# A change to a kernel

A Trainium2 kernel in raw Bass. Each change is traced through the code before it is run; then its result is given, and at the end why.

## The inputs

From the reference program:

~~~python
D_MODEL = 1024
BATCH = 1
SEQ = 512
DEPTH = 1
HEAD_DIM = 64
NSA_HEADS = 8
NSA_KV_GROUPS = 2
NSA_GROUP = NSA_HEADS // NSA_KV_GROUPS
NSA_WIDTH = NSA_HEADS * HEAD_DIM
NSA_KV_WIDTH = NSA_KV_GROUPS * HEAD_DIM
CMP_BLOCK = 32
CMP_STRIDE = 16
CMP_SPAN = CMP_BLOCK // CMP_STRIDE
CMP_HIDDEN = 256
SLC_BLOCK = 64
SLC_RATIO = SLC_BLOCK // CMP_STRIDE
SLC_TOPK = 16
OVERLAP_W = (1, 2, 2, 2, 1)
WINDOW = 512
WIN_QBLOCK = 128
REL_BUCKETS = 32
REL_MAX_DIST = 128
RWKV_HEADS = 8
RWKV_WIDTH = RWKV_HEADS * HEAD_DIM
LORA_W = 64
LORA_A = 64
LORA_G = 128
GN_EPS = 64e-5
D_FF = 2816
CONV_WIDTH = 3
RMS_EPS = 1e-6
NEG_INF = -1e30
FORCE = 1e9
RWKV_SIZES = (RWKV_WIDTH, RWKV_WIDTH, RWKV_WIDTH, LORA_W, LORA_A, LORA_G)
RWKV_IN_WIDTH = sum(RWKV_SIZES)
RWKV_SPLITS = tuple(np.cumsum(RWKV_SIZES)[:-1].tolist())
IN_WIDTH = sum(IN_SIZES)
IN_SPLITS = tuple(np.cumsum(IN_SIZES)[:-1].tolist())
A_HEADS = 8
A_HEAD_DIM = 64
A_WIDTH = A_HEADS * A_HEAD_DIM
IDX_HEADS = 8
B_HEADS = 4
def setup_inputs(seed=0):
    out = dict(first_inputs(seed))
    for name, value in second_inputs(seed + 1).items():
        if name != "x":
            out[name + "_2"] = value
    return out
def setup_inputs(seed=0):
    import zlib
    import numpy as np
    out = dict(_drawn_inputs(seed))
    spreads = {}
    factors = {'q_norm_g': 2.877,
     'cmp_pe_k': 3.638,
     'rwkv_w2': 3.032,
     'rwkv_ln_b': 5.189,
     'norm1_g_2': 3.024,
     'q_norm_g_2': 8.0,
     'k_norm_g_2': 8.0,
     'gla_out_norm_g_2': 6.266,
     'norm2_g_2': 3.37,
     'b_router_group_2': 8.0,
     'b_router_expert_2': 12.098}
    for name, (base, spread) in spreads.items():
        noise = np.random.default_rng([zlib.crc32(name.encode()), seed]).standard_normal(out[name].shape)
        drawn = base * np.exp(spread * noise) if base else spread * noise
        out[name] = jnp.asarray(drawn.astype(out[name].dtype))
    for name, factor in factors.items():
        out[name] = (out[name] * factor).astype(out[name].dtype)
    return out
~~~

## The kernel

This version passes the check below. Parts that the changes do not touch are left out, as marked.

~~~python
import math
from contextlib import ExitStack
import numpy as np
import concourse.bass as bass
from concourse import mybir
F32 = mybir.dt.float32
F32R = mybir.dt.float32r
BF16 = mybir.dt.bfloat16
I32 = mybir.dt.int32
U32 = mybir.dt.uint32
ALU = mybir.AluOpType
ACT = mybir.ActivationFunctionType
AX = mybir.AxisListType.X
P = 128
S, D = 512, 1024
TT = S // P
KD = D // P
# ... lines 18 to 20 left out
DH, NH, NG, NR = 64, 8, 2, 4
KVW = NG * DH
CB, CS, CHID = 32, 16, 256
# ... lines 24 to 49 left out
XG, XE, NE, DE = 4, 8, 32, 256
NTILE = 2 * S // P + NE - 1
def t5_bucket(n):
    large = 16 + (np.log(np.maximum(n, 1).astype(np.float32) / np.float32(16)) / np.float32(math.log(8))
                  * np.float32(16)).astype(np.int32)
    return np.where(n < 16, n, np.minimum(large, 31))
def level_mask(m):
    i = np.arange(P)
    return ((i[:, None] // (2 * m) == i[None, :] // (2 * m))
            & (i[:, None] // m % 2 == 1) & (i[None, :] // m % 2 == 0)).astype(np.float32)
def constants():
    i = np.arange(P)
    parts = {}
    parts["ident"] = np.eye(P)
    parts["ones64"] = (i[:, None] // 64 == i[None, :] // 64) * 1.0
    parts["allones"] = np.ones((P, P))
# ... lines 66 to 79 stand in the diff
    parts["gn_eps"] = np.full((P, 1), GN_EPS)
    parts["ln_back"] = np.full((P, 1), 0.5 * LN_SHIFT * math.log(2.0))
    where, at = {}, 0
    for k, v in parts.items():
        where[k] = (at, at + v.shape[1])
        at += v.shape[1]
    return np.concatenate(list(parts.values()), 1).astype(np.float32), where
def distance_tables():
    def one_hot(n):
        t = np.zeros((33, n.size), np.float32)
        t[t5_bucket(np.maximum(n, 0)), np.arange(n.size)] = n >= 0
        t[32] = np.where(n < 0, np.float32(NEG), 0)
        return t
    return np.concatenate([one_hot(np.arange(1024) - 511), one_hot(np.arange(640) - 127)], 1)
class Lane:
    def __init__(self, sem, one_at_a_time=False):
        self.sem, self.count, self.queue, self.seen = sem, 0, [], {}
        self.one_at_a_time = one_at_a_time
    def wait(self, *tokens):
        for t in tokens:
            if t is None:
                continue
            if isinstance(t, list):
                self.wait(*t)
                continue
            sem, value = t
            if self.seen.get(id(sem), 0) < value:
                self.seen[id(sem)] = value
                self.queue.append(lambda eng, s=sem, v=value: eng.wait_ge(s, v))
    def do(self, make, *after, signal=True):
        self.wait(*after)
        if self.one_at_a_time:
            self.wait(self.last())
# ... lines 113 to 116 left out
        self.queue.append(lambda eng, m=make, s=self.sem: m(eng).then_inc(s, 1))
        return (self.sem, self.count)
    def last(self):
        return (self.sem, self.count) if self.count else None
# ... lines 121 to 123 left out
class Channel:
    def __init__(self, sem):
        self.sem, self.count = sem, 0
    def dma(self, lane, out, in_, *after, slow=False):
        lane.wait(*after)
        self.count += 16
        lane.queue.append(lambda eng, s=self.sem: eng.dma_start(
            out, in_, allow_slow_non_contiguous=slow).then_inc(s, 16))
        return (self.sem, self.count)
class Slot:
    def __init__(self, t, channel=None):
        self.t, self.channel, self.free = t, channel, []
class Ring:
    def __init__(self, slots):
        self.slots, self.n = slots, 0
    def take(self):
        s = self.slots[self.n % len(self.slots)]
        self.n += 1
        return s
class Core:
    def __init__(self, nc, ctx, w):
        self.nc, self.ctx, self.w = nc, ctx, w
        self.names = {}
        self.pe, self.act, self.dve, self.pool, self.sp = (
            Lane(self.sem(f"done_{n}"), one_at_a_time=(n == "pool")) for n in ("pe", "act", "dve", "pool", "sp"))
        self.stores, self.deferred, self.side = [], [], []
        self.more_channel = self.channel("in_w_more")
# ... lines 151 to 153 left out
    def sem(self, name):
        name = self.fresh("sem " + name).replace("sem ", "")
        return self.ctx.enter_context(self.nc.semaphore(name))
    def channel(self, name):
        return Channel(self.sem(name))
    def sb(self, ctx, name, shape, dt=F32):
        name = self.fresh(name)
        return ctx.enter_context(self.nc.sbuf_tensor(name, shape, dt))
    def ring(self, ctx, name, n, shape, dt=F32, channels=False):
        return Ring([Slot(self.sb(ctx, f"{name}{i}", shape, dt),
                          self.channel(f"in_{name}{i}") if channels else None) for i in range(n)])
    def mm(self, out, lhsT, rhs, *after, start=True, stop=True, signal=True, loose=False):
        return self.pe.do(lambda e: e.matmul(out, lhsT, rhs, start=start, stop=stop, skip_group_check=loose),
                          *after, signal=signal)
    def tr(self, out, in_, *after, signal=True):
        n = in_.shape[0]
        return self.pe.do(lambda e: e.transpose(out, in_, self.c("ident")[0:n, 0:n]), *after, signal=signal)
    def a(self, out, in_, func, *after, bias=None, scale=None, accum=None):
        kw = {k: v for k, v in (("bias", bias), ("scale", scale), ("accum_out", accum)) if v is not None}
        return self.act.do(lambda e: e.activation(out, in_, func, **kw), *after)
    def tt(self, out, x, y, op, *after, lane=None):
        return (lane or self.dve).do(lambda e: e.tensor_tensor(out, x, y, op), *after)
    def ts(self, out, x, s1, op0, *after, s2=None, op1=None, lane=None):
        if op1 is None:
            return (lane or self.dve).do(lambda e: e.tensor_scalar(out, x, s1, None, op0), *after)
        return (lane or self.dve).do(lambda e: e.tensor_scalar(out, x, s1, s2, op0, op1), *after)
    def stt(self, out, x, s, y, op0, op1, *after):
        return self.dve.do(lambda e: e.scalar_tensor_tensor(out=out, in0=x, scalar=s, in1=y, op0=op0, op1=op1),
                           *after)
    def cp(self, out, x, *after, lane=None):
        return (lane or self.dve).do(lambda e: e.tensor_copy(out, x), *after)
# ... lines 185 to 188 left out
    def zero(self, out, *after, lane=None, value=0.0):
        return (lane or self.pool).do(lambda e: e.memset(out, value), *after)
    def c(self, name):
        lo, hi = self.where[name]
        return self.consts[:, lo:hi]
    def store(self, out, in_, *after, lane=None, channel=None):
        ch = channel or self.channel(f"store{len(self.stores)}")
        t = ch.dma(lane or self.sp, out, in_, *after)
        self.stores.append(t)
        return t
    def meet(self):
        self.flush()
        tokens = [x.last() for x in (self.pe, self.act, self.dve, self.pool)]
        for lane in (self.pe, self.act, self.dve, self.pool):
            lane.wait([t for t in tokens if t])
        self.met = tokens
# ... lines 205 to 207 left out
    def more_weights(self, ctx):
        s = Slot(self.sb(ctx, "w_more", [P, 8 * 512]), self.more_channel)
        s.free = [t for t in self.met if t]
        ring, base = self.wring, list(self.wring.slots)
        at = ring.n % len(base)
        self.wring = Ring(base[at:] + base[:at] + [s])
        ctx.callback(self.fewer_weights)
    def fewer_weights(self):
        ring = self.wring
        at = ring.n % 4
        order = ring.slots[at:] + ring.slots[:at]
        self.wring = Ring([s for s in order if s.channel is not self.more_channel])
# ... lines 220 to 222 left out
        slot.free = []
        return t
    def weights(self, src, at, n, ktiles=KD):
# ... lines 226 to 246 left out
    def project(self, bank, out, lhs, rhs, n, *after):
        for k in range(n):
            t = self.mm(out, lhs(k), rhs(k), *((bank.free,) + after if k == 0 else ()),
                        start=(k == 0), stop=(k == n - 1), signal=(k == n - 1))
        bank.free = []
        self.flush()
        return t
# ... lines 254 to 265 left out
        self.mm(out, lhsT[0], rhs[1], start=False, stop=False, signal=False)
        return self.mm(out, lhsT[1], rhs[0], start=False, stop=stop, signal=signal)
# ... lines 268 to 271 left out
        bank.free = []
        self.flush()
        return t
    def norm_to_fm(self, ctx, name, x, gain, gain_ready, ready, hT, hT_free, keep=None):
        junk = self.ring(ctx, f"{name}_h", 2, [P, D])
        st = self.sb(ctx, f"{name}_st", [P, 4 * TT])
        done = []
        for t in range(TT):
# ... lines 280 to 289 left out
            for half in range(2):
# ... lines 291 to 295 left out
                src = b.t[:, :].rearrange("p (k n) -> p k n", k=4)
                at = (slice(None), slice(half * 4, half * 4 + 4), slice(t * P, (t + 1) * P))
# ... lines 298 to 303 left out
    def to_fm(self, o, o_ready, oT):
        for f in range(4):
            b = self.banks.take()
            for t in range(TT):
                m = self.tr(b.t[:, t * P:(t + 1) * P], o[:, t, f * P:(f + 1) * P], o_ready[t], b.free,
                            signal=(t == TT - 1))
# ... lines 310 to 316 left out
        bank.free = [k0]
# ... lines 318 to 329 left out
        ch = self.channel(f"{name}_relb")
# ... lines 331 to 339 left out
        dram = self.nc.dram_tensor(f"{name}_dram", (NH, 640), F32, kind="Internal").ap()
# ... lines 341 to 344 left out
        sc, pr, pt = (self.ring(ctx, f"{name}_{x}", 3, [P, S]) for x in ("s", "p", "t"))
# ... lines 346 to 348 left out
        probs, turned, outs, sums = {}, {}, {}, {}
# ... lines 350 to 406 left out
def spread(ap, m, axis=2):
    shape = list(ap.shape)
    return ap.unsqueeze(axis).broadcast_to(shape[:axis] + [m] + shape[axis:])
def reversed_(ap):
    (pstep, p), (step, n) = ap.ap
    return bass.AP(tensor=ap.tensor, offset=ap.offset + step * (n - 1), ap=[[pstep, p], [-step, n]])
def nsa(K, outer, hT, ready, oT, spare):
# ... lines 414 to 416 left out
    ctx = ExitStack()
# ... lines 418 to 443 left out
    src = w_in.rearrange("(k p) n -> p k n", p=P)
# ... lines 445 to 452 left out
    s.free = [m]
# ... lines 454 to 459 left out
        b.free = [e]
# ... lines 461 to 470 left out
        b.free = [e]
        return m, e
    m, vs_ready = values(vs, v, 3 * P)
    s.free = [m]
# ... lines 475 to 489 left out
    s.free = [m]
    gate_ready = K.a(gate[:, :, :], b.t[:, 0:96].rearrange("p (t n) -> p t n", t=TT), ACT.Sigmoid, m)
    b.free = [gate_ready]
    NB = NG * NC
    hid = K.sb(ctx, "cmp_hid", [P, 5, 4, NB])
# ... lines 495 to 498 left out
    b.free = []
    pe_ready = K.cp(peT[:, :, :], b.t[:, 0:32].rearrange("p (j m) -> p j m", j=2), m)
    b.free = [pe_ready]
# ... lines 502 to 515 left out
        s.free = [m]
# ... lines 517 to 537 left out
    b.free = [vc_ready]
# ... lines 539 to 547 left out
        b.free = [k]
# ... lines 549 to 553 left out
    o_ready, soft, turned = {}, {}, {}
# ... lines 555 to 585 left out
        s.free, b.free = [m, k], [e]
        turned[i] = (t2, e, k)
# ... lines 588 to 598 left out
        t2.free = [m]
# ... lines 600 to 625 left out
def rwkv(K, ctx, hT, ready, oT):
# ... lines 627 to 635 left out
    for j, name in enumerate(names):
        src = w[name].rearrange("(k two) d -> k (two d)", two=2) if name == "rwkv_r_k" else \
# ... lines 638 to 646 left out
    b.free = [vec_ready]
# ... lines 648 to 650 left out
        s.free = [K.zero(s.t[:, 0:1])]
# ... lines 652 to 655 left out
    K.banks, side_banks = Ring(all_banks.slots[0:6]), Ring(all_banks.slots[6:8])
    def mixed(v, at, got, muc, out, out_free=None):
# ... lines 658 to 664 left out
        b.free = [e]
        k = mix(K, s.t, d.t[:, :], mu[:, muc:muc + 1], out, [e, d.free, vec_ready], out_free)
        s.free = d.free = [k]
# ... lines 668 to 671 left out
    s.free = [m]
# ... lines 673 to 688 left out
    parts = [lent.t[:, q * S:(q + 1) * S].rearrange("p (x t) -> p x t", x=4) for q in range(8)]
    all_slots = K.wring
    K.wring = Ring([s for s in all_slots.slots if s is not lent])
# ... lines 692 to 698 left out
    def project(f, free):
        s = K.wring.take()
        v = s.t[:, 0:8 * 384].rearrange("p (k n) -> p k n", k=KD)
        got = K.load(s, [(v[:, :, j * P:(j + 1) * P], w_in.rearrange("(k p) n -> p k n", p=P)[:, :, at + f * P:at + (f + 1) * P])
                         for j, at in enumerate((COL_R, COL_K, COL_V))])
        m, r_ready = yield from mixed(v, 0, got, f, rT, free)
        m, k_ready = yield from mixed(v, P, got, 4 + f, kT, free)
        m, v_ready = yield from mixed(v, 2 * P, got, 8 + f, vT, free)
        s.free = [m]
        tokens[f].update(rkv=(r_ready, k_ready, v_ready))
# ... lines 709 to 713 left out
        free = [lane.last() for lane in (K.pe, K.act, K.dve)]
# ... lines 715 to 718 left out
        b.free = [k]
# ... lines 720 to 724 left out
        b.free = [a_ready]
# ... lines 726 to 729 left out
        b.free = [g_ready]
# ... lines 731 to 746 left out
        b.free, t1.free = [k], [m]
# ... lines 748 to 751 left out
        t2.free = [kk_ready]
# ... lines 753 to 756 left out
        t1.free = [kp_ready]
# ... lines 758 to 765 left out
        t1.free = [bt_ready]
# ... lines 767 to 772 left out
        t1.free = [m]
        bv_ready = K.tt(bv, b.t[:, :], vT, ALU.mult, m, v_ready)
        b.free = [bv_ready]
# ... lines 776 to 779 left out
        for dst, src, r0 in ((Kt, kt[:, :, :], kt_ready), (Bt, bt[:, :, :], bt_ready), (Vt, v4(vT), v_ready)):
# ... lines 781 to 787 left out
        places_free.append([lane.last() for lane in (K.pe, K.act, K.dve)])
        tokens[f].update(ra=ra_ready, kt=kt_ready, bt=bt_ready, tm=tm_ready, zs=zs_ready, bv=bv_ready, g=g_ready)
    def norm(f, y_ready, done):
# ... lines 791 to 795 left out
        s1, s2, s3, s4 = (yst[:, f, j, :] for j in range(4))
# ... lines 797 to 801 left out
        t1.free = [k]
# ... lines 803 to 808 left out
        for n in range(TT):
            m = K.tr(b.t[:, n * P:(n + 1) * P], y[:, 2 * n:2 * n + 2, :].rearrange("p h d -> p (h d)"), k, b.free,
                     signal=(n == TT - 1))
        t1 = tmp.take()
        k = K.ts(t1.t[:, :], b.t[:, :], lng[:, f:f + 1], ALU.mult, m, t1.free, s2=lnb[:, f:f + 1], op1=ALU.add)
        b.free = [k]
        k = K.tt(t1.t[:, :], t1.t[:, :], bv, ALU.add, k, bv_ready)
        k = K.tt(oT[:, f, :], t1.t[:, :], gT, ALU.mult, k, g_ready)
        t1.free = [k]
        outs.append(k)
    outs, tokens, places_free = [], [{} for _ in range(4)], []
# ... lines 820 to 822 left out
    for f in range(4):
        now, own = kept[f % 2], tokens[f]
# ... lines 825 to 827 left out
        free = [lane.last() for lane in (K.pe, K.act, K.dve, K.pool)]
        am_ready = {}
        for u in range(8):
            hh, n = divmod(u, TT)
            hp = slice(hh * DH, (hh + 1) * DH)
            b = K.banks.take()
            K.mm(b.t[:, 0:256].rearrange("p (x t) -> p x t", x=2), kt[hp, n, :], ra[hp, n, :, :], b.free, kt_ready, ra_ready, signal=False)
            m = K.mm(b.t[:, 256:512].rearrange("p (x t) -> p x t", x=2), bt[hp, n, :], ra[hp, n, :, :], bt_ready)
            k = K.dve.do(lambda e, u=u, b=b: e.copy_predicated(
                AM[:, u, :, :], c("mask_rw").bitcast(I32).rearrange("p (x t) -> p x t", x=4),
                b.t[:, :].rearrange("p (x t) -> p x t", x=4)), m, ready0, free)
            b.free = [k]
            am_ready[u] = k
        inv_ready = []
        state = []
        for g in range(2):
            b = K.banks.take()
            for i in range(4):
                n, hh = i, g
                hp = slice(hh * DH, (hh + 1) * DH)
                m = K.mm(b.t[:, i * P:(i + 1) * P], ra[hp, n, 0, :], bt[hp, n, :], b.free, ra_ready, bt_ready,
# ... lines 849 to 855 stand in the diff
            eye = spread(c("ident"), 4, 1)
            k = K.tt(W[:, :, :], AM[:, 4 * g:4 * g + 4, 2, :], spread(c("lev0u"), 4, 1), ALU.mult, am_ready[4 * g + 3], free)
            w_r = K.tt(W[:, :, :], W[:, :, :], eye, ALU.add, k)
            k = K.tt(U[:, :, :], A[:, :, :], spread(c("lev0"), 4, 1), ALU.mult, a_low, free)
            u_r = K.tt(U[:, :, :], U[:, :, :], eye, ALU.add, k)
            state.append((A, W, U, Y, a_low, w_r, u_r))
        if f:
            K.side.append(norm(f - 1, y_done, tokens[f - 1]))
        if f < 3:
            K.side.append(prepare(f + 1))
        for lv in range(1, 7):
            for g in range(2):
                A, W, U, Y, a_low, w_r, u_r = state[g]
                s = level.take()
                am = K.tt(s.t[:, :, :], A[:, :, :], spread(c(f"lev{lv}"), 4, 1), ALU.mult, a_low, s.free, lane=K.pool)
                b = K.banks.take()
                for i in range(4):
                    m = K.mm(b.t[:, i * P:(i + 1) * P], s.t[:, i, :], W[:, i, :], am, w_r, b.free, signal=(i == 3))
# ... lines 874 to 885 left out
                w_r = K.tt(W[:, :, :], W[:, :, :], b1.t[:, :].rearrange("p (x t) -> p x t", x=4), ALU.add, m1)
# ... lines 887 to 937 left out
    K.banks, K.wring = all_banks, all_slots
    lent.free = [lane.last() for lane in (K.pe, K.act, K.dve, K.pool)]
    return outs
def merge(K, ctx, hT, oaT, obT, oa_ready, ob_ready, x):
# ... lines 942 to 947 left out
    for quarter in range(4):
        slots = []
# ... lines 950 to 993 left out
def add_product(K, w, aT, n, ready, x, more=None):
    done = [[] for _ in range(TT)]
    jobs = [(half, k0, slot0) for half in range(2) for slot0 in range(0, n, 8) for k0 in range(slot0, min(slot0 + 8, n), 2)]
    src = w.rearrange("(k p) n -> p k n", p=P)
    pieces, held = {}, {}
    def prepare(half, k0, slot0):
# ... lines 1000 to 1004 left out
        two = min(2, n - k0)
# ... lines 1006 to 1014 left out
        two, (c, cols, c_ready) = pieces.pop((half, k0))
# ... lines 1016 to 1028 left out
        c.free = [m]
    return done
def ffn(K, ctx, h2T, ready, x):
# ... lines 1032 to 1035 left out
    for j in range(4):
        src = w["conv_b"] if j == 3 else w["conv_w"][j:j + 1, :]
        small = sm.dma(K.act, conv_rows[FT * j:FT * (j + 1), :, :],
                       src.rearrange("o (two k p) -> (o k) two p", two=2, p=P))
    for two in range(2):
# ... lines 1041 to 1043 left out
        b.free = [cv_ready]
# ... lines 1045 to 1050 left out
        s.free = [K.zero(s.t[:, 0:2])]
    w_up = w["w_up"].rearrange("(k p) n -> p k n", p=P)
    pieces, held = {}, {}
# ... lines 1054 to 1065 left out
    for f in range(FT):
# ... lines 1067 to 1072 left out
        for two in range(2):
# ... lines 1074 to 1092 left out
        val.free = [k2]
        k = K.tt(gt.t[:, :], gt.t[:, :], sgm.t[:, 2:S + 2], ALU.mult, k, k2)
        sgm.free = [k]
        k = K.halves(fT[0][:, f % FH, :], fT[1][:, f % FH, :], gt.t[:, :], k, f_free)
        gt.free = [k]
        f_ready.append(k)
        n = len(f_ready)
        if n == FH or f + 1 == FT:
            done = add_product(K, w["w_down"][(f + 1 - n) * P:(f + 1) * P, :], fT, n, f_ready, x)
            f_free, f_ready = K.pe.last(), []
    return done
def selected_attention(K, ctx, hT, ready, oT, spare):
# ... lines 1105 to 1117 left out
    outer, ctx = ctx, ExitStack()
# ... lines 1119 to 1126 left out
    big_ready, _ = K.bias_table(ctx, "dsa", w["rel_bias_2"], big, relb)
# ... lines 1128 to 1130 left out
    src = w_in.rearrange("(k p) n -> p k n", p=P)
# ... lines 1132 to 1138 left out
        b.free = [iq_ready]
# ... lines 1140 to 1142 left out
    b.free = [ik_ready]
# ... lines 1144 to 1147 left out
    s.free = [m]
    iw_ready = K.ts(iw[:, :, :], b.t[:, 0:TT * IH].rearrange("p (t h) -> p t h", t=TT), IH ** -0.5, ALU.mult, m)
    b.free = [iw_ready]
    rel = K.ring(ctx, "idx_r", 3, [P, S])
    mask_ready = {}
    def select():
# ... lines 1154 to 1171 left out
        for last in [False] * (TOPK // 8 - 1) + [True]:
            for i in range(1, TT):
                n = (i + 1) * P
                sc, t8 = score[:, i, 0:n], top[:, i, :]
# ... lines 1176 to 1189 left out
        s.free = [m]
# ... lines 1191 to 1198 left out
        b.free = [v_ready]
        K.fill(per_product)
    s.free = [m]
# ... lines 1202 to 1204 left out
    ctx = outer
# ... lines 1206 to 1221 left out
def gla(K, ctx, hT, ready, oT):
# ... lines 1223 to 1246 left out
        b.free = [qk_ready]
    s.free = [m]
# ... lines 1249 to 1251 left out
    s.free = [m]
    glr_ready = K.a(glr[:, :], b.t[0:RANK, :], ACT.Copy, m)
    b.free = [glr_ready]
# ... lines 1255 to 1258 left out
    A = K.sb(ctx, "gla_A", [P, 2, 2, TT, P])
# ... lines 1260 to 1262 left out
    for j in range(2):
# ... lines 1264 to 1267 left out
        b.free = [kx]
# ... lines 1269 to 1272 left out
        t.free = [k]
# ... lines 1274 to 1278 left out
        x.free = [ks]
        k = K.tt(Lc[:, j, :, :], L[:, j, :, :], L[:, j, :, 32:33].broadcast_to([P, NCH, GC + 1]), ALU.subtract, ks)
# ... lines 1281 to 1286 left out
                    E2[:, j, 1:NCH, 0:1].rearrange("p n o -> p (n o)"), ALU.mult, e1, e2)
        b = K.banks.take()
        for n in range(TT):
            m = K.tr(b.t[:, n * P:(n + 1) * P], kt[:, j, n * P:(n + 1) * P], kt_r, b.free, signal=(n == TT - 1))
        ktm_r = K.a(ktm[:, j, :, :], b.t[:, :].rearrange("p (n t) -> p n t", n=TT), ACT.Copy, m)
        b.free = [ktm_r]
        for hh in range(2):
            hp = slice(hh * BK, (hh + 1) * BK)
            b = K.banks.take()
            for n in range(TT):
# ... lines 1297 to 1303 stand in the diff
    s, v, got = K.weights(w_in, COL2_VB, 512)
    for t in range(TT):
        b = K.banks.take()
        m = K.project(b, b.t[:, :], lambda k: hT[:, k, t * P:(t + 1) * P], lambda k: v[:, k, :], KD, got)
        vb_ready = K.a(vb[:, t, :], b.t[:, :], ACT.Copy, m)
        b.free = [vb_ready]
    s.free = [m]
    s, v, got = K.weights(w_in, COL2_RG, 512)
    for f in range(4):
        b, t = K.banks.take(), tmp.take()
        m = K.project(b, b.t[:, :], lambda k: v[:, k, f * P:(f + 1) * P], lambda k: hT[:, k, :], KD, got)
        e = K.a(t.t[:, :], b.t[:, :], ACT.Sigmoid, m, t.free)
        rg_ready = K.tt(rg[:, f, :], b.t[:, :], t.t[:, :], ALU.mult, m, e)
        b.free = t.free = [rg_ready]
    s.free = [m]
    Z = K.sb(ctx, "gla_Z", [P, 2, 2 * BV])
    z_r = [K.zero(Z[:, j, :]) for j in range(2)]
    o = K.sb(ctx, "gla_o", [P, TT, RW])
    o_r = {}
    for n in range(TT):
        for j in range(2):
# ... lines 1325 to 1330 left out
            for half in range(2):
                ch = 2 * n + half
# ... lines 1333 to 1348 left out
    for n in range(TT):
# ... lines 1350 to 1355 left out
        t.free = [k]
        k = K.ts(ms, ms, 1.0 / BV, ALU.mult, k, s2=RMS_EPS, op1=ALU.add)
        k = K.recip(rc, ms, k)
        k = K.a(rs, rc, ACT.Sqrt, k)
        o_r[n] = K.tt(o3, o3, spread(rs, BV), ALU.mult, k)
    for f in range(4):
        b = K.banks.take()
        for n in range(TT):
            m = K.tr(b.t[:, n * P:(n + 1) * P], o[:, n, f * P:(f + 1) * P], o_r[n], b.free, signal=(n == TT - 1))
        k = K.stt(oT[:, f, :], b.t[:, :], cols[:, 2:3], rg[:, f, :], ALU.mult, ALU.mult, m, rg_ready)
        b.free = [k]
    return k
def add_mixed(K, ctx, o1T, o2T, ready, x):
    K.cut_ring(ctx, 5)
    oT = tuple(K.sb(ctx, f"o_{n}", [P, KD, S], F32R) for n in ("hi", "lo"))
# ... lines 1371 to 1377 stand in the diff
    br = K.sb(ctx, "b_router", [P, XG + NE])
    small = sm.dma(K.act, wr[:, :, 0:XG], w["w_router_group_2"].rearrange("(k p) n -> p k n", p=P))
    small = sm.dma(K.act, wr[:, :, XG:], w["w_router_expert_2"].rearrange("(k p) n -> p k n", p=P))
    small = sm.dma(K.act, br[:, 0:XG], w["b_router_group_2"].rearrange("o n -> (o n)").partition_broadcast(P))
    small = sm.dma(K.act, br[:, XG:], w["b_router_expert_2"].rearrange("o n -> (o n)").partition_broadcast(P))
    lg = K.sb(ctx, "logits", [P, TT, XG + NE])
    pad = K.sb(ctx, "group_pad", [P, TT, XE])
    z = K.zero(pad[:, :, :], value=NEG)
    b = K.banks.take()
    for t in range(TT):
        m = K.project(b, b.t[:, t * 36:(t + 1) * 36], lambda k: hT[:, k, t * P:(t + 1) * P], lambda k: wr[:, k, :],
                      KD, small, ready)
    k = K.tt(lg[:, :, :], b.t[:, 0:TT * 36].rearrange("p (t n) -> p t n", t=TT), spread(br[:, :], TT, 1), ALU.add, m)
    b.free = [k]
    lg_r = k
    k = K.cp(pad[:, :, 0:XG], lg[:, :, 0:XG], k, z)
    top = K.sb(ctx, "mx", [P, 2, TT, 8])
    idx = K.sb(ctx, "mi", [P, 2, TT, 8], U32)
# ... lines 1396 to 1414 left out
    for g in range(XG):
        src = lg[:, :, XG + g * XE:XG + (g + 1) * XE]
        on = g1h[:, :, g:g + 1].broadcast_to([P, TT, XE])
# ... lines 1418 to 1433 left out
    mem = K.sb(ctx, "member", [P, 2, TT, NE])
    both = K.sb(ctx, "member2", [P, TT, NE])
    for j in range(2):
        for g in range(XG):
            k = K.tt(mem[:, j, :, g * XE:(g + 1) * XE], e1h[:, j, :, :], g1h[:, :, g:g + 1].broadcast_to([P, TT, XE]),
                     ALU.mult, e_r)
    k = K.tt(both[:, :, :], mem[:, 0, :, :], mem[:, 1, :, :], ALU.add, k)
    b = K.banks.take()
    for t in range(TT):
        m = K.mm(b.t[:, t * NE:(t + 1) * NE], c("before"), both[:, t, :], k, b.free, start=True, stop=(t == 0))
        for u in range(t):
            m = K.mm(b.t[:, t * NE:(t + 1) * NE], c("allones"), both[:, u, :], start=False, stop=(u == t - 1))
    for t in range(TT):
        m = K.mm(b.t[:, TT * NE:(TT + 1) * NE], c("allones"), both[:, t, :], start=(t == 0), stop=(t == TT - 1))
    cnt = K.sb(ctx, "counts", [P, 4, NE])
    n_e, tl, end, base = (cnt[:, q, :] for q in range(4))
    rank = K.sb(ctx, "rank", [P, TT, NE])
# ... lines 1451 to 1458 stand in the diff
    k = K.dve.do(lambda e: e.tensor_tensor_scan(end, onesr[:, :], tl, 0.0, ALU.mult, ALU.add), k, z)
# ... lines 1460 to 1516 stand in the diff
        K.pool.wait(st_r, g.free, h_stored)
        g.channel.count += 16
        K.pool.queue.append(lambda e, g=g, n=n: e.indirect_dma_start(
# ... lines 1520 to 1541 stand in the diff
        for half in range(2):
            b = K.banks.take()
            for j in range(4):
                q = half * 4 + j
                m = K.tr(b.t[:, j * P:(j + 1) * P], g.t[:, q:D:KD], g_r, b.free, signal=(j == 3))
            src = b.t[:, :].rearrange("p (k n) -> p k n", k=4)
            e = K.a(t.t[:, half * 4:half * 4 + 4, :], src, ACT.Copy, m, t.free) if half else \
                K.cp(t.t[:, 0:4, :], src, m, t.free)
            b.free = [e]
            if half == 0:
                e0 = e
        g.free = [m]
# ... lines 1554 to 1584 stand in the diff
            m = K.project(b, b.t[:, :], lambda k: ht.t[:, k, :], lambda k: s2.t[:, k, half * 512:(half + 1) * 512],
                          2, d_r, e)
            dst = yb.t[:, half * 512:(half + 1) * 512]
            q = K.a(dst, b.t[:, :], ACT.Copy, m, yb.free) if half else K.cp(dst, b.t[:, :], m, yb.free)
            b.free = [q]
            if half == 0:
                q0 = q
        ht.free = s2.free = [m]
        t = K.store(ys[n * P:(n + 1) * P, :], yb.t[:, :], q, q0, lane=K.act, channel=yb.channel)
# ... lines 1594 to 1619 stand in the diff
        s.free = [k]
        K.store(out[t * P:(t + 1) * P, :], x[:, t, :], k)
def build(nc, w, consts, dist, where, out, probes=()):
    with ExitStack() as ctx:
        K = Core(nc, ctx, w)
        K.where = where
        K.probe = dict(probes)
        K.banks = Ring([Slot(ctx.enter_context(nc.psum_tensor(f"bank{i}", [P, 512], F32))) for i in range(8)])
        K.consts = K.sb(ctx, "consts", [P, consts.shape[1]])
        K.dist_dram = dist
        x = K.sb(ctx, "x_res", [P, TT, D])
        K.wring = K.ring(ctx, "w", 3, [P, 8 * 512], channels=True)
        xin = [K.channel(f"x_in{t}").dma(K.sp, x[:, t, :], w["x"][t * P:(t + 1) * P, :]) for t in range(TT)]
        K.consts_ready = K.channel("const_in").dma(K.act, K.consts[:, :], consts)
        for lane in (K.pe, K.act, K.dve, K.pool):
            lane.wait(K.consts_ready)
        gch = K.channel("gain_in")
        def normed(name, gname, ready, hT, keep=None):
            with ExitStack() as c2:
                gain = K.sb(c2, "norm_gain", [P, D])
                g = gch.dma(K.act, gain[:, :], w[gname].rearrange("o n -> (o n)").partition_broadcast(P))
                done = K.norm_to_fm(c2, name, x, gain[:, :], g, ready, hT, K.pe.last(), keep)
                K.meet()
            return done
        def probe(name, ap):
            if name in K.probe:
                K.meet()
                K.sp.wait([t for t in K.met if t])
                K.store(K.probe[name], ap)
        def block_buffers(c1):
            return K.sb(c1, "hT", [P, KD, S]), K.sb(c1, "oaT", [P, 4, S]), K.sb(c1, "obT", [P, 4, S])
        with ExitStack() as c1:
            hT, oaT, obT = block_buffers(c1)
            ready = normed("n1", "attn_norm_g", xin, hT)
            probe("hT", hT[:, :, :])
            with ExitStack() as c2:
                oa = nsa(K, c2, hT, ready, oaT, obT)
                K.meet()
            probe("oaT", oaT[:, :, :])
            with ExitStack() as c2:
# ... lines 1660 to 1662 left out
            with ExitStack() as c2:
                done = merge(K, c2, hT, oaT, obT, oa, ob, x)
                K.meet()
        probe("x1", x[:, :, :])
        with ExitStack() as c1:
            hp = tuple(K.sb(c1, f"h2_{n}", [P, KD, S], F32R) for n in ("hi", "lo"))
            ready = normed("n2", "ffn_norm_g", done, hp)
            with ExitStack() as c2:
                done = ffn(K, c2, hp, ready, x)
                K.meet()
        probe("x2", x[:, :, :])
        with ExitStack() as c1:
            hT, oaT, obT = block_buffers(c1)
            ready = normed("n3", "norm1_g_2", done, hT)
            with ExitStack() as c2:
                K.more_weights(c2)
                oa = selected_attention(K, c2, hT, ready, oaT, obT)
                K.meet()
            probe("o2aT", oaT[:, :, :])
            with ExitStack() as c2:
                K.more_weights(c2)
                ob = gla(K, c2, hT, ready, obT)
                K.meet()
            probe("o2bT", obT[:, :, :])
            with ExitStack() as c2:
                done = add_mixed(K, c2, oaT, obT, [oa, ob], x)
# ... lines 1689 to 1700 stand in the diff
        block.sync(K.sp.run)
        block.scalar(K.act.run)
        block.gpsimd(K.pool.run)
        block.vector(K.dve.run)
        block.tensor(K.pe.run)
_INS = [
    "x", "attn_norm_g", "w_in", "rel_bias", "q_norm_g", "k_norm_g", "cmp_pe_k", "cmp_w1_k", "cmp_w2_k",
    "cmp_pe_v", "cmp_w1_v", "cmp_w2_v", "rwkv_mu", "rwkv_w0", "rwkv_w2", "rwkv_a0", "rwkv_a2", "rwkv_g2",
    "rwkv_k_k", "rwkv_k_a", "rwkv_r_k", "rwkv_ln_g", "rwkv_ln_b", "w_proj_a", "w_proj_b", "w_out",
    "ffn_norm_g", "w_up", "conv_w", "conv_b", "w_down", "norm1_g_2", "w_in_2", "q_norm_g_2", "k_norm_g_2",
    "rel_bias_2", "gla_gate_w2_2", "gla_gate_b_2", "gla_out_norm_g_2", "w_out_2", "norm2_g_2",
    "w_router_group_2", "b_router_group_2", "w_router_expert_2", "b_router_expert_2", "w_exp_gate_2",
    "w_exp_up_2", "w_exp_down_2",
# ... lines 1714 to 1733 left out
~~~

## The check

Each version is built for the chip and then run in the instruction-level simulator with its race detector on. The run must end, and the outputs must be finite and agree with the reference within bounds. A version can fail by a data race, a semaphore race, a deadlock, NaN or inf, wrong values, a read of memory that it has not written, or a refusal by the build. The simulator fills memory that was never written with NaN and refuses most reads of bytes that still belong to an earlier tile.

## Change 1, to the kernel above

~~~diff
--- before.py
+++ after.py
@@ -66,14 +66,15 @@
     parts["before"] = (i[:, None] < i[None, :]) * 1.0
     strict, upto = (i[:, None] < i[None, :]) * 1.0, (i[:, None] <= i[None, :]) * 1.0
     parts["mask_rw"] = np.concatenate([strict, upto, strict, upto], 1)
-    parts["mask_low4"] = np.tile(strict.T, (1, 4))
+    parts["mask_low"] = strict.T
     same = i[:, None] // GC == i[None, :] // GC
-    parts["mask_gla"] = np.tile(upto * same, (1, 4))
+    parts["mask_gla"] = upto * same
     parts["lev0u"] = level_mask(1).T
     for lv in range(7):
         parts[f"lev{lv}"] = level_mask(1 << lv)
     parts["valid_c"] = np.stack([(i + P * t >= CB - 1) * 1.0 for t in range(TT)], 1)
     parts["iota"] = np.tile(np.arange(XE * 1.0), (P, 1))
+    parts["slot_no"] = np.tile(np.arange(P * 1.0), (P, 1))
     parts["tile_no"] = np.tile(np.arange(NTILE * 1.0), (P, 1))
     parts["token_no"] = i[:, None] + P * np.arange(TT)[None, :] * 1.0
     parts["eps"] = np.full((P, 1), RMS_EPS)
@@ -849,7 +850,7 @@
                          signal=(i == 3))
             A = Alow[g]
             a_low = K.dve.do(lambda e, A=A, b=b: e.copy_predicated(
-                A[:, :, :], c("mask_low4").bitcast(I32).rearrange("p (x t) -> p x t", x=4),
+                A[:, :, :], spread(c("mask_low").bitcast(I32), 4, 1),
                 b.t[:, :].rearrange("p (x t) -> p x t", x=4)), m, ready0, free)
             b.free = [a_low]
             W, U, Y = WU[g]
@@ -1297,7 +1298,7 @@
                 ts_ = slice(n * P, (n + 1) * P)
                 m = K.mm(b.t[:, ts_], kt[hp, j, ts_], qt[hp, j, ts_], kt_r, qt_r, b.free, signal=(n == TT - 1))
             a_r = K.dve.do(lambda e, b=b, j=j, hh=hh: e.copy_predicated(
-                A[:, j, hh, :, :], c("mask_gla").bitcast(I32).rearrange("p (x t) -> p x t", x=4),
+                A[:, j, hh, :, :], spread(c("mask_gla").bitcast(I32), 4, 1),
                 b.t[:, :].rearrange("p (x t) -> p x t", x=4)), m, ready0)
             b.free = [a_r]
         pair.append((qt_r, zs_r, ktm_r, a_r))
@@ -1371,7 +1372,31 @@
     o_ready = [K.halves(oT[0][:, k, :], oT[1][:, k, :], (o1T if k < 4 else o2T)[:, k % 4, :], ready[k // 4])
                for k in range(KD)]
     return add_product(K, K.w["w_out_2"], oT, KD, o_ready, x)
-def moe(K, ctx, hT, ready, h_dram, h_stored, x, x_ready, out):
+class ExpertWeights:
+    def __init__(self, K, ctx):
+        self.K, self.held, self.n = K, {}, 0
+        self.dring = K.ring(ctx, "wd", 4, [P, 2, D], channels=True)
+        for s in self.dring.slots:
+            s.free = [t for t in K.met if t]
+    def fetch(self, which=None, ready=None):
+        K, n = self.K, self.n
+        self.n += 1
+        s, s2 = K.wring.take(), self.dring.take()
+        K.sp.wait(ready, s.free, s2.free)
+        s.free, s2.free = [], []
+        v = s.t[:, :].rearrange("p (two k n) -> p two k n", two=2, k=KD)
+        s.channel.count += 32
+        s2.channel.count += 16
+        def issue(e):
+            at = slice(n, n + 1) if which is None else bass.ds(e.value_load(which, min_val=0, max_val=NE - 1), 1)
+            for two, src in ((0, K.w["w_exp_gate_2"]), (1, K.w["w_exp_up_2"])):
+                e.dma_start(v[:, two, :, :], src[at, :, :].rearrange("o (p k) n -> p (o k) n", k=KD)
+                            ).then_inc(s.channel.sem, 16)
+            e.dma_start(s2.t[:, :, :], K.w["w_exp_down_2"][at, :, :].rearrange("o (p k) n -> p (o k) n", k=2)
+                        ).then_inc(s2.channel.sem, 16)
+        K.sp.queue.append(issue)
+        self.held[n] = (s, v, (s.channel.sem, s.channel.count), s2, (s2.channel.sem, s2.channel.count))
+def moe(K, ctx, ew, hT, ready, h_dram, h_stored, x, x_ready, out):
     nc, w, c = K.nc, K.w, K.c
     sm = K.channel("moe_small")
     wr = K.sb(ctx, "w_router", [P, KD, XG + NE])
@@ -1451,8 +1476,8 @@
     kr = K.cp(rank[:, :, :], b.t[:, 0:TT * NE].rearrange("p (t n) -> p t n", t=TT), m)
     k = K.cp(n_e, b.t[:, TT * NE:(TT + 1) * NE], m)
     b.free = [k]
-    k = K.ts(tl, n_e, 0.5, ALU.is_gt, k)
-    for q in range(1, TT):
+    k = K.ts(tl, n_e, P + 0.5, ALU.is_gt, k)
+    for q in range(2, TT):
         k = K.stt(tl, n_e, P * q + 0.5, tl, ALU.is_gt, ALU.add, k)
     onesr = K.sb(ctx, "moe_ones", [P, NE])
     z = K.zero(onesr[:, :], value=1.0)
@@ -1460,57 +1485,56 @@
     end_r = k
     k = K.tt(base, end, tl, ALU.subtract, k)
     tile_ = K.sb(ctx, "tile_of", [P, TT, NE])
-    where_ = K.sb(ctx, "slot_where", [P, 2, TT, NE])
+    beyond = K.sb(ctx, "beyond", [P, TT, NE])
     prod = K.sb(ctx, "pos_prod", [P, TT, NE])
-    posf = K.sb(ctx, "posf", [P, 2, 2, TT])
-    posi = K.sb(ctx, "posi", [P, 2, 2, TT], U32)
-    kb = k
+    posf = K.sb(ctx, "posf", [P, 3, 2, TT])
+    posi = K.sb(ctx, "posi", [P, 2, TT], U32)
+    own = c("tile_no")[:, 0:NE]
+    k = K.stt(base, base, float(NE - 1), own, ALU.add, ALU.subtract, k)
     k = K.ts(tile_[:, :, :], rank[:, :, :], P - 0.5, ALU.is_gt, kr)
+    k = K.tt(beyond[:, :, :], tile_[:, :, :], spread(base, TT, 1), ALU.mult, k)
     for q in range(2, TT):
         k = K.stt(tile_[:, :, :], rank[:, :, :], P * q - 0.5, tile_[:, :, :], ALU.is_gt, ALU.add, k)
     k = K.stt(rank[:, :, :], tile_[:, :, :], -float(P), rank[:, :, :], ALU.mult, ALU.add, k)
-    k = K.tt(tile_[:, :, :], tile_[:, :, :], spread(base, TT, 1), ALU.add, k, kb)
-    k = K.stt(where_[:, 0, :, :], tile_[:, :, :], float(P), rank[:, :, :], ALU.mult, ALU.add, k)
-    k = K.stt(where_[:, 1, :, :], rank[:, :, :], float(NTILE), tile_[:, :, :], ALU.mult, ALU.add, k)
-    for q in range(2):
+    k = K.tt(tile_[:, :, :], tile_[:, :, :], beyond[:, :, :], ALU.add, k)
+    k = K.tt(tile_[:, :, :], tile_[:, :, :], spread(own, TT, 1), ALU.add, k)
+    for q, src in enumerate((tile_, rank)):
         for j in range(2):
-            k = K.tt(prod[:, :, :], mem[:, j, :, :], where_[:, q, :, :], ALU.mult, k)
+            k = K.tt(prod[:, :, :], mem[:, j, :, :], src[:, :, :], ALU.mult, k)
             k = K.red(posf[:, q, j, :], prod[:, :, :], ALU.add, k)
-    pos_r = K.cp(posi[:, :, :, :], posf[:, :, :, :], k)
-    cmp_ = K.sb(ctx, "tile_cmp", [P, NTILE, NE])
-    tef = K.sb(ctx, "tile_ef", [P, NTILE])
-    tei = K.sb(ctx, "tile_ei", [P, NTILE], I32)
-    k = K.tt(cmp_[:, :, :], spread(end, NTILE, 1), spread(c("tile_no"), NE, 2), ALU.is_le, end_r)
+    pair_tile, pair_slot = posf[:, 0, :, :], posf[:, 1, :, :]
+    in_slot = K.sb(ctx, "in_slot", [P, 2, TT, P])
+    in_tile = K.sb(ctx, "in_tile", [P, 2, TT, NTILE])
+    slot_tok = K.sb(ctx, "slot_tok", [P, NTILE], U32)
+    for j in range(2):
+        last = lambda y, n: y[:, j, :].unsqueeze(2).broadcast_to([P, TT, n])
+        k = K.tt(in_slot[:, j, :, :], spread(c("slot_no"), TT, 1), last(pair_slot, P), ALU.is_equal, k)
+        k = K.tt(in_tile[:, j, :, :], spread(c("tile_no"), TT, 1), last(pair_tile, NTILE), ALU.is_equal, k)
+        k = K.tt(in_tile[:, j, :, :], in_tile[:, j, :, :], spread(c("token_no"), NTILE), ALU.mult, k)
+    b = K.banks.take()
+    for j in range(2):
+        for t in range(TT):
+            m = K.mm(b.t[:, 0:NTILE], in_slot[:, j, t, :], in_tile[:, j, t, :], k, b.free,
+                     start=(j + t == 0), stop=(j == 1 and t == TT - 1))
+    st_r = K.cp(slot_tok[:, :], b.t[:, 0:NTILE], m)
+    b.free = [st_r]
+    k = K.stt(posf[:, 2, :, :], pair_tile, float(P), pair_slot, ALU.mult, ALU.add, k)
+    pos_r = K.cp(posi[:, :, :], posf[:, 2, :, :], k)
+    NF = NTILE - NE
+    cmp_ = K.sb(ctx, "tile_cmp", [P, NF, NE])
+    tef = K.sb(ctx, "tile_ef", [P, NF])
+    tei = K.sb(ctx, "tile_ei", [P, NF], I32)
+    k = K.tt(cmp_[:, :, :], spread(end, NF, 1), spread(own[:, 0:NF], NE, 2), ALU.is_le, end_r)
     k = K.red(tef[:, :], cmp_[:, :, :], ALU.add, k)
     k = K.ts(tef[:, :], tef[:, :], float(NE - 1), ALU.min, k)
     te_r = K.cp(tei[:, :], tef[:, :], k)
-    tab = nc.dram_tensor("slot_token", (NTILE * P, 1), U32, kind="Internal").ap()
-    zt = K.sb(ctx, "zero_tab", [P, NTILE], U32)
-    tok = K.sb(ctx, "tokens", [P, TT], U32)
-    slot_tok = K.sb(ctx, "slot_tok", [P, NTILE], U32)
-    k = K.zero(zt[:, :], lane=K.dve, value=0)
-    z_s = K.store(tab.rearrange("(p t) o -> p (t o)", p=P), zt[:, :], k)
-    k = K.cp(tok[:, :], c("token_no"))
-    sc = K.channel("scatter")
-    K.pool.wait(z_s, k, pos_r)
-    for j in range(2):
-        for t in range(TT):
-            sc.count += 16
-            K.pool.queue.append(lambda e, j=j, t=t: e.indirect_dma_start(
-                out=tab[:, :], out_offset=bass.IndirectOffsetOnAxis(ap=posi[:, 1, j, t:t + 1], axis=0),
-                in_=tok[:, t:t + 1], in_offset=None).then_inc(sc.sem, 16))
-    sc_r = (sc.sem, sc.count)
-    K.stores.append(sc_r)
-    st_r = K.channel("slot_tok_in").dma(K.pool, slot_tok[:, :], tab.rearrange("(p t) o -> p (t o)", p=P), sc_r)
     ys = nc.dram_tensor("slot_out", (NTILE * P, D), F32, kind="Internal").ap()
-    wg, wu, wd = w["w_exp_gate_2"], w["w_exp_up_2"], w["w_exp_down_2"]
     gring = K.ring(ctx, "gath", 3, [P, D], channels=True)
-    dring = K.ring(ctx, "wd", 4, [P, 2, D], channels=True)
     hgT = K.ring(ctx, "hgT", 2, [P, KD, P])
-    hd = K.ring(ctx, "hid", 2, [P, 2, DE])
+    hd = K.ring(ctx, "hid", 2, [P, 2 * P])
     hdT = K.ring(ctx, "hidT", 2, [P, 2, P])
     yr = K.ring(ctx, "yout", 2, [P, D], channels=True)
-    gathered, wts = {}, {}
+    gathered = {}
     y_stored = []
     def gather(n):
         g = gring.take()
@@ -1520,22 +1544,7 @@
             out=g.t[:, :], out_offset=None, in_=h_dram[:, :],
             in_offset=bass.IndirectOffsetOnAxis(ap=slot_tok[:, n:n + 1], axis=0)).then_inc(g.channel.sem, 16))
         gathered[n] = (g, (g.channel.sem, g.channel.count))
-    def fetch(n):
-        s, s2 = K.wring.take(), dring.take()
-        K.sp.wait(te_r, s.free, s2.free)
-        v = s.t[:, :].rearrange("p (two k n) -> p two k n", two=2, k=KD)
-        s.channel.count += 32
-        s2.channel.count += 16
-        def issue(e, n=n, s=s, s2=s2, v=v):
-            r = e.value_load(tei[0:1, n:n + 1], min_val=0, max_val=NE - 1)
-            for two, src in ((0, wg), (1, wu)):
-                e.dma_start(v[:, two, :, :], src[bass.ds(r, 1), :, :].rearrange("o (p k) n -> p (o k) n", k=KD)
-                            ).then_inc(s.channel.sem, 16)
-            e.dma_start(s2.t[:, :, :], wd[bass.ds(r, 1), :, :].rearrange("o (p k) n -> p (o k) n", k=2)
-                        ).then_inc(s2.channel.sem, 16)
-        K.sp.queue.append(issue)
-        wts[n] = (s, v, (s.channel.sem, s.channel.count), s2, (s2.channel.sem, s2.channel.count))
-    turned, hidden, hidden_t = {}, {}, {}
+    turned, hidden = {}, {}
     def turn(n):
         g, g_r = gathered.pop(n)
         t = hgT.take()
@@ -1554,31 +1563,24 @@
         turned[n] = (t, e, e0)
     def up(n):
         t, e, e0 = turned.pop(n)
-        s, v, w_r, s2, d_r = wts[n]
+        s, v, w_r, s2, d_r = ew.held[n]
         b = K.banks.take()
-        m = K.project(b, b.t[:, :].rearrange("p (two n) -> p two n", two=2), lambda k: t.t[:, k, :],
-                      lambda k: v[:, :, k, :], KD, w_r, e, e0)
+        for two in range(2):
+            for q in range(2):
+                at = (2 * two + q) * P
+                m = K.project(b, b.t[:, at:at + P], lambda k: v[:, two, k, q:DE:2], lambda k: t.t[:, k, :],
+                              KD, w_r, e, e0)
         s.free = [m]
         t.free = [m]
-        hb = hd.take()
-        k = K.a(hb.t[:, 0, :], b.t[:, 0:DE], ACT.Sigmoid, m, hb.free)
-        k = K.tt(hb.t[:, 0, :], hb.t[:, 0, :], b.t[:, 0:DE], ALU.mult, k)
-        k = K.tt(hb.t[:, 1, :], hb.t[:, 0, :], b.t[:, DE:2 * DE], ALU.mult, k)
-        b.free = [k]
-        hidden[n] = (hb, k)
-    def turn_hidden(n):
-        hb, k = hidden.pop(n)
-        ht = hdT.take()
-        b = K.banks.take()
-        for j in range(2):
-            m = K.tr(b.t[:, j * P:(j + 1) * P], hb.t[:, 1, j:DE:2], k, b.free, signal=(j == 1))
-        hb.free = [m]
-        e = K.cp(ht.t[:, :, :], b.t[:, 0:2 * P].rearrange("p (k n) -> p k n", k=2), m, ht.free)
-        b.free = [e]
-        hidden_t[n] = (ht, e)
+        hb, ht = hd.take(), hdT.take()
+        k = K.a(hb.t[:, :], b.t[:, 0:2 * P], ACT.Sigmoid, m, hb.free)
+        k = K.tt(hb.t[:, :], hb.t[:, :], b.t[:, 0:2 * P], ALU.mult, k)
+        k = K.tt(ht.t[:, :, :].rearrange("p q n -> p (q n)"), hb.t[:, :], b.t[:, 2 * P:4 * P], ALU.mult, k, ht.free)
+        hb.free = b.free = [k]
+        hidden[n] = (ht, k)
     def down(n):
-        ht, e = hidden_t.pop(n)
-        s, v, w_r, s2, d_r = wts.pop(n)
+        ht, e = hidden.pop(n)
+        s, v, w_r, s2, d_r = ew.held.pop(n)
         yb = yr.take()
         for half in range(2):
             b = K.banks.take()
@@ -1594,26 +1596,28 @@
         yb.free = [t]
         y_stored.append(t)
     gather(0)
-    for n in range(NTILE + 3):
+    gather(1)
+    for n in range(NTILE + 2):
+        if n + 2 < NTILE:
+            gather(n + 2)
         if n < NTILE:
-            fetch(n)
-            if n + 1 < NTILE:
-                gather(n + 1)
             turn(n)
-        if 0 <= n - 3:
-            down(n - 3)
+        if 0 <= n - 2:
+            down(n - 2)
+            if ew.n < NE:
+                ew.fetch()
+            elif ew.n < NTILE:
+                ew.fetch(tei[0:1, ew.n - NE:ew.n - NE + 1], te_r)
         if 0 <= n - 1 < NTILE:
             up(n - 1)
-        if 0 <= n - 2 < NTILE:
-            turn_hidden(n - 2)
     for t in range(TT):
-        s, ch = dring.take(), K.channel(f"fin{t}")
-        K.pool.wait(y_stored[-2:], s.free)
+        s, ch = ew.dring.take(), K.channel(f"fin{t}")
+        K.pool.wait(y_stored[-2:], s.free, pos_r)
         for j in range(2):
             ch.count += 16
             K.pool.queue.append(lambda e, s=s, ch=ch, j=j, t=t: e.indirect_dma_start(
                 out=s.t[:, j, :], out_offset=None, in_=ys[:, :],
-                in_offset=bass.IndirectOffsetOnAxis(ap=posi[:, 0, j, t:t + 1], axis=0)).then_inc(ch.sem, 16))
+                in_offset=bass.IndirectOffsetOnAxis(ap=posi[:, j, t:t + 1], axis=0)).then_inc(ch.sem, 16))
         k = (ch.sem, ch.count)
         for j in range(2):
             k = K.stt(x[:, t, :], s.t[:, j, :], weight[j][:, t:t + 1], x[:, t, :], ALU.mult, ALU.add, k, wt_r, x_ready[t])
@@ -1689,12 +1693,15 @@
                 K.meet()
             probe("x3", x[:, :, :])
             h_dram = nc.dram_tensor("h_rows", (S, D), F32, kind="Internal").ap()
-            n_stores = len(K.stores)
-            ready = normed("n4", "norm2_g_2", done, hT, keep=h_dram)
-            h_stored = K.stores[n_stores:]
             with ExitStack() as c2:
                 K.more_weights(c2)
-                moe(K, c2, hT, ready, h_dram, h_stored, x, done, out)
+                ew = ExpertWeights(K, c2)
+                for _ in range(4):
+                    ew.fetch()
+                n_stores = len(K.stores)
+                ready = normed("n4", "norm2_g_2", done, hT, keep=h_dram)
+                h_stored = K.stores[n_stores:]
+                moe(K, c2, ew, hT, ready, h_dram, h_stored, x, done, out)
                 K.meet()
         K.sp.wait(K.stores)
         block = ctx.enter_context(nc.Block())
~~~

### Trace

1. Hunks in order.
 - Constants: `mask_low4` and `mask_gla` shrink from 512 to 128 columns; `slot_no` (128 columns) is new.
 - Two `copy_predicated` masks become `spread(..., 4, 1)`.
 - `ExpertWeights`: owns the `wd` ring (4 slots); `fetch` moves there and uses the SP lane, `K.wring` and their channels.
 - Tile count: `tl` now counts only tiles beyond the first per expert.
 - Positions: `beyond`, `posf[P,3,2,TT]`, `posi[P,2,TT]`; the DRAM scatter table is replaced by one-hot `in_slot`, `in_tile` and 8 matmuls in one bank.
 - `cmp_`, `tef`, `tei` shrink to `NF`=7 columns.
 - `up` produces transposed hidden values; `turn_hidden` goes.
 - Loop: `gather` runs two ahead, `fetch` follows `down`; the final gather adds `pos_r`.
 - `build`: extra weights, ring and four fetches move before the `n4` norm.

2. Masks. `strict.T` is [P,128]; the spread gives [P,4,128] with a zero step, matching `A[:, :, :]` and the bank viewed as x=4. The old tile repeated the same 128 columns, so each of four blocks sees the same bits. It is a VectorE SBUF read with element steps after dim 0. Closed.

3. Does the new numbering fit 39 tiles? Expert e keeps tile e. `n_e > 128.5`, `> 256.5` and `> 384.5` give ceil(n/128)-1 extra tiles. Each extra needs at least 129 pairs for its expert, or 128 more after that, so 1024 pairs give at most 7 extras. 32+7 = `NTILE` = 2·512/128+31 = 39. Closed.

4. Run the position formula. `base` = end - tl + 31 - e. For rank 40: `tile_`=0, `beyond`=0, tile = e, slot 40. For rank 130: `tile_`=1, `beyond`=base, tile = 1+base_old+31-e+e = 32+base_old, slot 130-128=2. For rank 300: `tile_`=2, tile = 33+base_old, slot 44. `beyond` is formed before `tile_` grows past 1, and `rank` is corrected before `tile_` receives the base. Both orders are right.

5. The `kb` wait on `base` was dropped. Is `base` read too early? `K.tt(beyond, ...)` waits on the token of the preceding `K.ts`, a later count of the same DVE semaphore. VectorE is strict FIFO, and reaching that count needs every earlier increment, including the one for `base`. Closed.

6. Slot table. `in_slot[:, j, t, :]` is [128 tokens,128 slots], `in_tile` is [128 tokens,39] holding the token number. With `start` only at j=t=0 and `stop` at j=1,t=3, the eight products add into columns 0:39 of one bank, 156 bytes. Each (slot, tile) has at most one token, so each sum is one integer up to 511, or 0 for an empty slot. The first flag clears bits and overwrites, the next seven add, as the Trainium skill's PSUM page states. VectorE alone evacuates it, converting to U32 in SBUF. The matmuls wait on the last DVE token `k`; `gather` waits on `st_r`. An empty slot names token 0, so no unwritten row is read.

7. Overflow experts. For overflow tile f, the count of `end <= f` is the first expert with end > f; `own[:, 0:7]` supplies f = 0..6. `fetch` number 32 reads `tei[0:1, 0:1]`, number 38 reads column 6. `te_r` is waited on by SP before the load. Unused tiles clamp to 31. `held[n]` then matches tile n. Closed.

8. Fetch schedule. Four fetches fill wring slots 0..3 and wd slots 0..3. At n=2, `down(0)` sets wd slot 0 free; `up(0)` ran at n=1 and set wring slot 0 free; fetch 4 waits on both. At n=20, `down(18)` precedes fetch 22, whose slot 2 was last used by fetch 18. At n=36, `down(34)` precedes fetch 38; after it `ew.n`=39 and nothing more is fetched. `up(4)` at n=5 finds `held[4]` made at n=2. Semaphore targets rise by 32 and 16, and every wait is for the full total. Local names n, s, s2, v and `which` belong to each call, so the closures do not slip. No cycle appears.

9. Gather ring: 0 and 1 go first; at n=1, gather 3 takes slot 0, freed by `turn(0)`. At n=20, gather 22 takes the slot of 19, already turned. At n=36, gather 38 is last.

10. `up`. `v[:, two, k, q:DE:2]` has 128 columns, so output partition m is hidden unit 2m+q. The contraction rows d = 8p+k match the transposed `g.t[:, q:D:KD]`. Four groups run one after another in one bank, at columns 0, 128, 256 and 384; a later first flag clears bits, not finished data. Gate is 0:256 and up is 256:512. Sigmoid on ScalarE, then two VectorE products, each with one PSUM operand, follow in a token chain. `ht[p,q]` is unit 2p+q, matching `(p k)` of the down weights. Is `ht` overwritten early? At n=3, `down(1)` precedes `up(2)`, and `down(0)` at n=2 had already freed slot 0. Closed.

11. Final combine. wd takes 39..42 give slots 3,0,1,2, all freed by downs 35..38. `posi[:, j, t:t+1]` holds 128·tile+slot, the row in `ys`. The last two stores are the last counts of both `yout` channels. Closed.

12. Moved allocation. SP is outside `meet`, so do the early fetches overwrite live bytes? `wd` slots and `w_more` carry `K.met` from after `add_mixed`. Base slots carry the `free` that the ring restoration leaves. `n_stores` is read after the fetches, which add nothing to `K.stores`, so `h_stored` still holds the norm's rows.

13. Norm scratch. Before, the 16 KiB `w_more` came after the norm's release; now moe's small tensors may take those bytes. Does a store of `keep` from `junk` still read them? The line that frees or waits is left out. In the passing version a fetch into `w_more` had no printed wait on `h_stored` either, so any ordering must lie in the hidden part; if that ordering covers only SP's DMAs, VectorE writes could race. This stays an unresolved risk, not a finding.

14. Space: constants lose 2,560 bytes; `in_slot` and `in_tile` add 5,344, `beyond` 512, while `cmp_` loses 4,096, `hid` 2,048 and `slot_where` 1,024. Growth is negative in moe.

15. No fault follows from printed lines. The riskiest new access is the reuse of the norm scratch beside the row stores; next is the early fetch into reused slots, closed by `K.sp.wait(ready, s.free, s2.free)` with `K.met` in the new slots. The forecast is a pass, with a data race as the main alternative.

Verdict before the run: it passes the check (chance of passing: 68 in 100).

### Result

The version failed with a data race.

~~~text
RaceCondition: Single-core race (core 0)
WRITE(moe_ones) without proper synchronization with prior op READ(n4_h0) that updates store4 to 16, but this WRITE only waited on store4 >= 0. The prior op is SDMA packets on HWDGE queue of SP (qSPDynamicHW) engines 0,1,2,3,4,5,6,7,8,9,10,11,12,13,14,15 (#111 on engine 0).
Prior Instruction I-224 :  SP DMACopy wait:S[done_dve]>=1274 out=[dt.float32@h_rows_set+262144:[[1024, 128], [1, 1024]]] in=[dt.float32@n4_h0_set:[[1024, 128], [1, 1024]]] queue=qSPDynamicHW mode=Copy oob_is_err=True cce_op=AluOpType.bypass single_packet=False ant_dge_precooked=True  update:S[store4]+=16
Current Instruction I-2845 :  PL Memset wait:S[done_pool]>=99 out=[dt.float32@moe_ones_set:[[32, 128], [1, 32]]] mode=Const constant=1065353216  update:S[done_pool]++1
  Fi
~~~

## Trying a fix

Step 13 left this hazard open: PL Memset I-2845 writes `moe_ones` over `n4_h0`, still read by SP's store I-224; `store4` was waited on only at 0. ScalarE, VectorE and Pool must wait on `h_stored` before `moe`, covering every tensor placed over the norm scratch.

~~~diff
--- before.py
+++ after.py
@@ -1702,4 +1702,6 @@
                 ready = normed("n4", "norm2_g_2", done, hT, keep=h_dram)
                 h_stored = K.stores[n_stores:]
+                for lane in (K.act, K.dve, K.pool):
+                    lane.wait(h_stored)
                 moe(K, c2, ew, hT, ready, h_dram, h_stored, x, done, out)
                 K.meet()
~~~

The three waits stand before every write and DMA that `moe` queues on those lanes. PE writes only PSUM, and SP's fetches fill slots allocated before the norm. The stores need nothing from `moe`, so no cycle forms, and no space is added. A second race or wrong values in the later expert loop, which this stop may have hidden, is the main risk. Chance of passing: 85 in 100.

The patched version passed the check.

The run confirms that the waits on `h_stored` close the race and that the check finds no second fault behind it; the patched version was not run on a chip. The fault is cured, with the order set lane-wide: writes to bytes outside the norm scratch wait too, so the router's start no longer overlaps the row stores. The same wait could stand in `normed` after `K.meet()` when `keep` is given. No run tested one lane's wait alone.

## Why change 1 failed

Engines that have met say nothing of a DMA's read that none of them has waited for: here, for Pool's write, it is the DMA's completion semaphore that frees the source. Before, `w_more`, 16,384 bytes against 12,352 of norm scratch, likely covered those bytes, leaving SP weight DMAs to write them; in one ring a later write follows an earlier read, which covers the bytes that both DMAs put on the same DMA engine; nothing orders the two across engines. On a chip the Trainium skill's DMA page gives that same semaphore as the ordering, and without that wait ones could reach `h_rows`.

The trace in hindsight. Step 13 stood at the fault and left it: "This stays an unresolved risk, not a finding." It took the deciding line as left out. The store's own line is left out, but the printed code was enough to suspect the race: the `with` block in `normed`, the four lanes in `meet`, SP as the default lane of `store`, and `K.zero(onesr[:, :], value=1.0)` without a token. Laying out the new order, `gain` 4,096 bytes then `n4_h0`, and summing the printed `moe` tensors up to `rank`, 5,072 bytes, would likely have put `moe_ones` in `n4_h0`.

Step 13 also inferred that "any ordering must lie in the hidden part". The passing order itself, with `w_more` likely over the scratch and written from the stores' own queue, offers a protection that needs no hidden wait where store and fetch meet in one ring. The step named VectorE as the possible writer; the reported one is Pool, and the patched version holds both, with ScalarE.

Step 12 noted "SP is outside `meet`" but asked only about writes by the fetches, not about stores still reading. Step 14 does not ask which bytes are shared. Step 15 ranked this very reuse as the riskiest access and still forecast a pass.

To carry over. When a change moves an allocation across a scope whose buffers feed outgoing DMAs, list what now lands on the released bytes and check that each writer is ordered after the store's read: for instance by a wait that rests on the store's semaphore or, for a later DMA's packet in the same ring, by that ring's order. An engine-only meeting point such as `meet` does not cover a DMA that none of its engines has waited for.
